# A change to a kernel

A Trainium2 kernel in raw Bass. Each change is traced through the code before it is run; then its result is given, and at the end why.

## The inputs

From the reference program:

~~~python
D_MODEL = 1024
BATCH = 1
SEQ = 1024
DEPTH = 1
N_META = 16
GRID_W = 64
BRANCH_W = D_MODEL // 2
D_MIX = 3 * BRANCH_W
NORM_EPS = 1e-6
NA_HD = 64
NA_HEADS = BRANCH_W // NA_HD
WIN_R = 8
WIN_C = 16
GLA_HEADS = 4
GLA_DV = BRANCH_W // GLA_HEADS
GLA_DK = GLA_DV // 2
GLA_KW = GLA_HEADS * GLA_DK
GLA_LR = 16
GLA_NORMALIZER = 16.0
GLA_CHUNK = 64
GLA_NORM_EPS = 1e-5
RW_N = 64
RW_HEADS = BRANCH_W // RW_N
RW_W_LORA = 64
RW_A_LORA = 64
RW_V_LORA = 32
RW_GN_EPS = 64e-5
CONV_W = 3
NA_COLS = 4 * BRANCH_W
GLA_COLS = 2 * GLA_KW + 2 * BRANCH_W + 2 * GLA_LR
RW_SHIFT_COLS = 3 * BRANCH_W + 2 * RW_W_LORA + 2 * RW_A_LORA
RW_COLS = RW_SHIFT_COLS + BRANCH_W
P_IN = NA_COLS + GLA_COLS + RW_COLS
_first_inputs = first_inputs
_narrow_inputs = first_inputs
DEPTH_2 = 2
N_MIXERS = 2
HEAD_DIM = 64
N_Q_HEADS = D_MODEL // HEAD_DIM
N_KV_HEADS = N_Q_HEADS // 4
GQA_GROUP = N_Q_HEADS // N_KV_HEADS
WINDOW = 128
BLOCK = 128
ROT_DIM = HEAD_DIM // 4
ROPE_THETA = 500000.0
def setup_inputs(seed=0):
    out = dict(first_inputs(seed))
    for name, value in second_inputs(seed + 1).items():
        if name != "x":
            out[name + "_2"] = value
    return out
def setup_inputs(seed=0):
    import zlib
    import numpy as np
    out = dict(_drawn_inputs(seed))
    spreads = {}
    factors = {'attn_sink_2': 64.0, 'lru_b_rgate_2': 55.421, 'lru_b_igate_2': 33.595}
    for name, (base, spread) in spreads.items():
        noise = np.random.default_rng([zlib.crc32(name.encode()), seed]).standard_normal(out[name].shape)
        drawn = base * np.exp(spread * noise) if base else spread * noise
        out[name] = __import__('jax').numpy.asarray(drawn.astype(out[name].dtype))
    for name, factor in factors.items():
        out[name] = (out[name] * factor).astype(out[name].dtype)
    return out
~~~

## The kernel

This version passes the check below. Parts that the changes do not touch are left out, as marked.

~~~python
from contextlib import ExitStack, contextmanager
import numpy as np
import concourse.bass as bass
from concourse import mybir
F32 = mybir.dt.float32
I32 = mybir.dt.int32
U32 = mybir.dt.uint32
ALU = mybir.AluOpType
ACT = mybir.ActivationFunctionType
AX = mybir.AxisListType
P = 128
D = 1024
KD = D // P
SEQ = 1024
META = 16
CH = 64
# ... lines 17 to 20 left out
NC = SEQ // CH
# ... lines 22 to 27 left out
HALF = (slice(0, 64), slice(64, 128))
# ... lines 29 to 36 left out
NE, FF, CAP = 16, 1024, 128
# ... lines 38 to 42 left out
        self.sem, self.n = sem, 0
    def up(self, by=1):
        self.n += by
        return self.sem, by
# ... lines 47 to 64 left out
    def sem(self, name):
        t = Tally(self.ctx.enter_context(self.nc.semaphore(f"{name}_{self.number}")))
        self.tallies.append(t)
        return t
# ... lines 69 to 82 left out
        st = Stage(k, sb, ctx)
        yield st
        st.restart()
def constants(k, sb):
# ... lines 87 to 93 left out
    def keep_where(ap, cols, base, col, part):
        gp.wait_ge(*done.now())
        gp.affine_select(out=ap, in_=ap, compare_op=ALU.is_ge, fill=0.0, base=base, pattern=[[col, cols]],
                         channel_multiplier=part).then_inc(*done.up())
# ... lines 98 to 113 left out
def block_one_norm(k, c, ps, io, hnT, sb):
    nc = k.nc
    with stage(k, sb) as st:
# ... lines 117 to 128 left out
        def sync(sp):
# ... lines 130 to 135 left out
            for i, at in enumerate((2 * BW, BW)):
                sp.dma_start(k.first[i][:, :, :], w3[:, :, at:at + P]).then_inc(*k.first_in[i].up(16))
# ... lines 138 to 157 left out
        def vector(ve):
            ve.memset(eps[:, :], 1e-6).then_inc(*eps_set.up())
            ve.wait_ge(g_in.sem, 16)
            for k in range(1, n + 2):
# ... lines 162 to 166 left out
                if k >= 2:
                    u, r = (k - 2) % 4, rows[k - 2]
                    ve.wait_ge(turned.sem, k - 1)
                    for half in range(2):
                        part = ps[2 * u + half][:, 0:512].rearrange("p (b t) -> p b t", b=4)[:, :, 0:r]
                        g = gcol[:, 4 * half:4 * half + 4].unsqueeze(2).broadcast_to([P, 4, r])
                        ve.tensor_tensor(hnT[:, 4 * half:4 * half + 4, col[k - 2]], part, g,
# ... lines 174 to 206 left out
def attention_branch(k, c, ps, io, hnT, mix, sb):
    nc = k.nc
    with stage(k, sb) as st:
# ... lines 210 to 248 left out
        V, K, Q, G = range(4)
# ... lines 250 to 255 left out
        at = {}
        for b, (kind, p) in enumerate(blocks):
            at[kind, p] = (b, sum(len(span_of[x]) for x, _ in blocks[:b]))
        turns_before = lambda s: 5 * sum(s > at[K, p][1] for p in range(NP))
# ... lines 260 to 265 left out
        def turn_bank(p, i):
            return ps[6 + (at[K, p][1] + 1 + 5 * p + i) % 2]
        def spans_done(b):
            kind, p = blocks[b]
            return at[kind, p][1] + len(span_of[kind])
# ... lines 271 to 283 left out
        def setup_gpsimd(gp):
            def select(ap, base, part, h, r, q):
                gp.wait_ge(*mask_built.now())
                gp.affine_select(out=ap, in_=ap, compare_op=ALU.is_ge, fill=NEG, base=base,
                                 pattern=[[0, h], [r, 4], [q, ap.shape[3]]], channel_multiplier=part).then_inc(*mask_built.up())
# ... lines 289 to 368 left out
        def span_free(pe, s):
            for p in range(NP):
                i = s - at[K, p][1] - 1
# ... lines 372 to 376 left out
        def project_tensor(pe, kind, p, lo, hi):
            b, s = at[kind, p]
# ... lines 379 to 391 left out
        def turn_tensor(pe, p, i):
            pe.wait_ge(*taken(at[V, p][1] + 2))
            if i < 2:
                pe.wait_ge(*taken(at[K, p][1] + i - 1))
# ... lines 396 to 401 left out
        def fill_tensor(pe, t, part):
            p = t // STEPS
            if p == NP - 1:
                lo = 2 * (t % STEPS) + part
                project_tensor(pe, G, p, lo, lo + 1)
                return
            lo = 8 * (t % STEPS) + 4 * part
            if lo < 24:
                project_tensor(pe, V, p + 1, lo, lo + 4)
            elif lo < 48:
# ... lines 412 to 417 left out
        def scores_tensor(pe, t):
            if t % STEPS == 0:
                pe.wait_ge(*taken(at[Q, t // STEPS][1] + 1))
# ... lines 421 to 475 left out
        def span_scalar(ac, kind, p, j):
            s = at[kind, p][1] + j
# ... lines 478 to 485 left out
            elif kind == K:
# ... lines 487 to 516 left out
        def gate_scalar(ac, p):
            for j in range(2):
                s = at[G, p][1] + j
# ... lines 520 to 558 left out
        def gate_vector(ve, p):
            for j in range(2):
                s = slice(512 * j, 512 * j + 512)
                ve.wait_ge(sig.sem, 2 * p + j + 1)
                ve.tensor_tensor(gate[:, p, s], bank_of(at[G, p][1] + j)[:, :], gate[:, p, s], ALU.mult).then_inc(*gated.up())
# ... lines 564 to 623 left out
def keep_masks(st, gp, done):
# ... lines 625 to 627 left out
    for d, at in ((0, 0), (1, CH - 1)):
        gp.memset(keep[:, d, :].rearrange("p (c t) -> p c t", t=CH)[:, :, at:at + 1], 0.0).then_inc(*done.up())
# ... lines 630 to 643 left out
def gla_branch(k, c, ps, io, hnT, mix, sb):
    nc = k.nc
    with stage(k, sb) as st:
# ... lines 647 to 650 left out
        gd, up = st.sb("gla_gd", [48, COLS]), st.sb("gla_up", [48, 2 * P])
# ... lines 652 to 658 left out
        S = [st.sb(f"gla_state{d}", [P, NC + 2, P]) for d in range(2)]
# ... lines 660 to 672 left out
        units = [("gd", 0, j, 0) for j in range(3)] + [("v", 0, j, 0) for j in range(2)]
        units += [("low", 0, j, d) for j in range(3) for d in range(2)]
        units += [("v", 0, j, 0) for j in range(2, 5)] + [("k", 0, j, 0) for j in range(3)] + [("q", 0, j, 0) for j in range(2)]
        units += [("low", 1, j, d) for j in range(3) for d in range(2)] + [("v", 1, j, 0) for j in range(5)]
        units += [("k", 1, j, 0) for j in range(3)] + [("q", 1, j, 0) for j in range(2)]
        units += [("sum", 0, j, h) for j in range(2) for h in range(2)]
        units += [("gate", p, j, h) for p in range(2) for h in range(2) for j in range(2)]
        units += [("sum", 1, j, h) for j in range(2) for h in range(2)]
        number = {name: u for u, name in enumerate(units)}
# ... lines 682 to 685 left out
        def claim(pe, *name):
            u = number[name]
            before = sum(reads(units[x]) for x in range(u % 3, u, 3))
# ... lines 689 to 694 left out
        def emptied_by(*name):
            u = number[name]
            return emptied[u % 3].sem, sum(reads(units[x]) for x in range(u % 3, u + 1, 3))
# ... lines 698 to 1031 left out
        def decay_vector(ve, p, j):
            n, first = len(chunks_of(j)), chunks_of(j)[0]
            for d in range(2):
                at = (1, NC)[d] if j == 0 else first + 1 - 2 * d
                ve.wait_ge(outer.sem, 2 * (5 * p + j) + d + 1)
                ve.wait_ge(ended.sem, 3 * p + 3)
                ve.tensor_tensor(S[d][:, at:at + n, :], ps[5 + d][:, 0:n * P].rearrange("p (c v) -> p c v", v=P),
# ... lines 1039 to 1129 left out
def rwkv_branch(k, c, ps, io, hnT, mix, sb):
    nc = k.nc
    with stage(k, sb) as st:
        PAIRS, GROUPS, FULL = 4, 5, 4
# ... lines 1134 to 1144 left out
        S, eps = st.sb("rw_state", [P, 2, CH]), st.sb("rw_eps", [P, 1])
        m_sc = [st.sb(f"rw_mask{d}", [P, P]) for d in range(2)]
        m_inv = [st.sb(f"rw_mask_inv{x}", [P, CH]) for x in range(2)]
        eye = st.sb("rw_eye", [P, CH])
        w3 = w_blocks(io["w_in"][0])
        s0 = slice(M0, COLS)
        g, small_in, small_done = st.sem("rw_setup"), st.sem("rw_small_in"), st.sem("rw_small_done")
        w_in = [st.sem(f"rw_w_in{i}") for i in range(3)]
        projected, copied, mixed_in, ranked, lora, tanhed = (st.sem(n) for n in (
            "projected", "raw_copied", "convolved", "low_rank", "lora", "tanhed"))
        padded, summed, excluded, grown, first_grown, ended, alpha_k, alpha_meta = (st.sem(n) for n in (
            "padded", "summed", "excluded", "grown", "first_grown", "ended", "alpha_k", "alpha_meta"))
        squared, totalled, capped, rooted, keyed, scaled_r, built = (st.sem(n) for n in (
            "squared", "totalled", "capped", "rooted", "keyed", "scaled_r", "kb_ar_built"))
        mixed_k, bonus_in, bonused, bonus_out, sig, gated = (st.sem(n) for n in (
            "mixed_k", "bonus_in", "bonus_summed", "bonus_out", "sigmoid", "gated"))
        scored, masked, p0_first, p0_made, inv_masked, eyed = (st.sem(n) for n in (
# ... lines 1162 to 1167 stand in the diff
        akv_made, akv_copied, w_made, w_copied, u_made, u0_copied, u1_copied = (st.sem(n) for n in (
            "akv_made", "akv_copied", "w_made", "w_copied", "u_made", "u0_copied", "u1_copied"))
        qp_first, q_made, p_made, ds_made, q_ready, p_ready, ds_ready = (st.sem(n) for n in (
            "qp_first", "q_made", "p_made", "ds_made", "q_ready", "p_ready", "ds_ready"))
        stepped, state, y_added = st.sem("stepped"), st.sem("state"), st.sem("y_added")
        n_sum, n_cent, n_sq, n_var, n_root, n_chain, n_done = (st.sem(n) for n in (
            "gn_sum", "gn_centred", "gn_squared", "gn_var", "gn_root", "gn_chain", "gn_done"))
        mix_out = st.sem("mix_out")
        class Lane:
            def __init__(self, G):
                t, n = work[G % 2], 1 if G % GROUPS == 0 else FULL
                self.G, self.n, self.p, self.q = G, n, G // GROUPS, G % GROUPS
                self.first = [0, 0] if self.q == 0 else [1 + FULL * (self.q - 1), 1 + NC - FULL * self.q]
                self.F = FULL * self.p + self.q - 1
                self.bank = ps[3 * (G % 2):3 * (G % 2) + 3]
                self.SC = t[:, 0:4 * n * P].rearrange("p (d h c t) -> p d h c t", d=2, h=2, t=P)
                self.KBT = t[:, 2048:2048 + 4 * n * CH].rearrange("p (h d c t) -> p h d c t", d=2, h=2, t=CH)
                self.VU = t[:, 3072:3072 + 4 * n * CH].rearrange("p (d h c t) -> p d h c t", d=2, h=2, t=CH)
                part = lambda i: t[:, 4096 + 512 * i:4096 + 512 * i + 2 * n * CH]
                tall = lambda i: part(i).rearrange("p (h c t) -> p h c t", h=2, t=CH)
                flat = lambda i: part(i).rearrange("p (d c t) -> p d c t", d=2, t=CH)
# ... lines 1189 to 1199 stand in the diff
                return slice(self.first[d], self.first[d] + self.n)
        K_ = lambda d: HALF[d]
        B_ = lambda d: HALF[1 - d]
        slot_k = lambda d: slice(CH * d, CH * d + CH)
        slot_b = lambda d: slice(CH - CH * d, 2 * CH - CH * d)
        sa, sr = slice(0, CH), slice(CH, 2 * CH)
        def temps(p):
            z, x = work[p % 2], work[1 - p % 2]
            return ([z[:, COLS * i:COLS * i + COLS] for i in range(4)], z[:, 4 * COLS:5 * COLS + 2], x[:, 0:COLS + 2],
                    [x[:, COLS + 2 + COLS * i:2 * COLS + 2 + COLS * i] for i in range(3)],
                    x[:, 4 * COLS + 2:4 * COLS + 2 + SEQ])
        def norm_tmp(p, i):
            return work[(p + 1) % 2][:, COLS + 512 * i:COLS + 512 * i + 512]
        keep = keep_masks(st, nc.gpsimd, g)
        def spans_done(p, block):
# ... lines 1215 to 1219 left out
        def setup_gpsimd(gp):
            def select(ap, n, base, col, part):
                gp.wait_ge(*g.now())
                gp.affine_select(out=ap, in_=ap, compare_op=ALU.is_ge, fill=0.0, base=base, pattern=[[col, n]],
                                 channel_multiplier=part).then_inc(*g.up())
# ... lines 1225 to 1259 left out
        def group_gpsimd(gp, G):
            L = Lane(G)
            gp.wait_ge(masked.sem, 4 * G + 4)
            for d in range(2):
                gp.tensor_tensor(L.TT[B_(d)], L.SC[B_(d), d, :, :, sa],
                                 eye[B_(d), :].unsqueeze(1).unsqueeze(1).broadcast_to([CH, 2, L.n, CH]),
# ... lines 1266 to 1341 left out
        def r_tensor(pe, p, j, lo=0, hi=KD):
            if lo == 0:
                if p == 0:
                    pe.wait_ge(copied.sem, 4 + j)
                elif j == 0:
                    pe.wait_ge(p_ready.sem, GROUPS * p)
                elif j == 1:
# ... lines 1349 to 1384 left out
        def scores_tensor(pe, G, d):
            L = Lane(G)
            if d == 0:
# ... lines 1388 to 1391 left out
                elif L.q == 1:
# ... lines 1393 to 1404 left out
        def powers_tensor(pe, G, second):
# ... lines 1406 to 1408 left out
            elif L.q >= 2:
                pe.wait_ge(q_ready.sem, 2 * (G - 1))
            for i in range(L.n):
                for h, d in (((1, 0), (0, 1)) if second else ((0, 0), (1, 1))):
                    x = pe.matmul(L.tall(2)[B_(d), h, i, :], AR[d][HALF[h], L.first[d] + i, sa],
                                  KB[d][HALF[h], L.first[d] + i, slot_b(d)])
            x.then_inc(*(p0_made if second else p0_first).up())
        def a_tensor(pe, G):
            L = Lane(G)
            pe.wait_ge(inv_masked.sem, G + 1)
            for i in range(L.n):
                for d in range(2):
                    x = pe.matmul(L.tall(2)[B_(d), :, i, :], AR[d][:, L.first[d] + i, sa], c["ident"][:, :])
# ... lines 1422 to 1430 left out
        def v_turn_tensor(pe, G):
            L = Lane(G)
            pe.wait_ge(a_copied.sem, G + 1)
            for i in range(L.n):
                for d in range(2):
                    at = CH * (L.first[d] + i)
                    x = pe.matmul(L.tall(2)[K_(d), :, i, :], v[:, at:at + CH], c["ident"][:, :])
            x.then_inc(*v_turned.up())
        def m0_t(L, d, h, i):
            return L.SC[B_(d), d, h, i, sa]
        def power(L, e, d, h, i):
            return L.M[e % 2][B_(d), h, i, :]
        def power_t(L, e, d, h, i):
            return m0_t(L, d, h, i) if e == 0 else L.MT[e][B_(d), h, i, :]
        def square_wait(pe, G, e):
            if e == 0:
                pe.wait_ge(inv_masked.sem, G + 1)
                pe.wait_ge(kb_copied.sem, 2 * G + 2)
                return
            pe.wait_ge(m_copied.sem, 5 * G + e)
            if e == 5:
                pe.wait_ge(m5_second.sem, G + 1)
            elif e == 1:
                pe.wait_ge(mt1_first.sem, G + 1)
                pe.wait_ge(mt1_copied.sem, G + 1)
            else:
                pe.wait_ge(mt_copied.sem, 3 * G + e - 1)
                if e > 2:
                    pe.wait_ge(mt_second.sem, 2 * G + e - 2)
        def square_unit(pe, L, e, h, i, side):
            for d in range(2):
                x = pe.matmul(L.tall(0)[side(d), h, i, :], power_t(L, e, d, h, i), power(L, e, d, h, i))
            return x
        def square_t_unit(pe, L, e, h, i, side):
            for d in range(2):
                x = pe.matmul(L.tall(1)[side(d), h, i, :], power(L, e, d, h, i), power_t(L, e, d, h, i))
            return x
        def inverse_wait(pe, G, e):
            if e == 1:
                pe.wait_ge(eyed.sem, 2 * G + 2)
                pe.wait_ge(akv_copied.sem, G + 1)
            else:
                pe.wait_ge(tt_added.sem, 5 * G + e - 1)
        def inverse_unit(pe, L, e, h, i):
            for d in range(2):
                x = pe.matmul(L.tall(2)[B_(d), h, i, :], power(L, e, d, h, i), L.TT[B_(d), h, i, :])
            return x
        def squares_tensor(pe, G, e):
            L = Lane(G)
            square_wait(pe, G, e)
            for h, i in L.units():
                x = square_unit(pe, L, e, h, i, B_)
# ... lines 1483 to 1488 stand in the diff
            for h, i in L.units():
                x = square_unit(pe, L, e, h, i, B_)
            x.then_inc(*m_made.up())
        def inverse_tensor(pe, G, e):
            L = Lane(G)
            inverse_wait(pe, G, e)
            for h, i in L.units():
                x = inverse_unit(pe, L, e, h, i)
            x.then_inc(*tt_made.up())
        def first_level_tensor(pe, G):
            L = Lane(G)
            square_tensor(pe, G, 1)
            for h, i in L.units():
                x = square_t_unit(pe, L, 1, h, i, B_)
            x.then_inc(*mt_made.up())
            inverse_tensor(pe, G, 1)
        def level_tensor(pe, G, e):
            squares_tensor(pe, G, e)
            if e:
                inverse_tensor(pe, G, e)
        def fourth_level_tensor(pe, G):
            L = Lane(G)
            square_wait(pe, G, 4)
            inverse_wait(pe, G, 4)
            for h, i in L.units():
                x = square_unit(pe, L, 4, h, i, K_)
                y = inverse_unit(pe, L, 4, h, i)
            x.then_inc(*m_made.up())
            y.then_inc(*tt_made.up())
        def last_level_tensor(pe, G):
            square_wait(pe, G, 5)
            inverse_tensor(pe, G, 5)
        def akv_unit(pe, L, h, i):
            for d in range(2):
                x = pe.matmul(L.tall(2)[B_(d), h, i, :], L.SC[K_(d), d, h, i, sa], L.VU[K_(d), d, h, i, :])
            return x
        def akv_tensor(pe, G):
            L = Lane(G)
            pe.wait_ge(v_copied.sem, 2 * G + 2)
            for h, i in L.units():
                x = akv_unit(pe, L, h, i)
            x.then_inc(*akv_made.up())
        def last_level_and_akv_tensor(pe, G):
            L, N = Lane(G - 1), Lane(G)
            square_wait(pe, G - 1, 5)
            inverse_wait(pe, G - 1, 5)
            pe.wait_ge(v_copied.sem, 2 * G + 2)
            old, new = L.units(), N.units()
            for u in range(len(new)):
                if u < len(old):
                    x = inverse_unit(pe, L, 5, *old[u])
                    if u == len(old) - 1:
                        x.then_inc(*tt_made.up())
                x = akv_unit(pe, N, *new[u])
            x.then_inc(*akv_made.up())
        def wu_unit(pe, L, b, h, i):
            for d in range(2):
                x = pe.matmul(L.tall(b)[K_(d), h, i, :], L.TT[B_(d), h, i, :], (L.aT, L.AKV)[b][B_(d), h, i, :])
            return x
        def wu_tensor(pe, G):
            L = Lane(G)
            pe.wait_ge(tt_added.sem, 5 * G + 5)
            for b, made in ((0, w_made), (1, u_made)):
                for h, i in L.units():
                    x = wu_unit(pe, L, b, h, i)
                x.then_inc(*made.up())
        def first_level_and_wu_tensor(pe, G):
            L, N = Lane(G - 1), Lane(G)
            old, new = L.units(), N.units()
            square_tensor(pe, G, 1)
            pe.wait_ge(tt_added.sem, 5 * (G - 1) + 5)
            for u in range(len(new)):
                x = square_t_unit(pe, N, 1, *new[u], B_)
                if u == len(new) - 1:
                    x.then_inc(*mt_made.up())
# ... lines 1564 to 1567 left out
            inverse_wait(pe, G, 1)
            for u in range(len(new)):
                x = inverse_unit(pe, N, 1, *new[u])
                if u == len(new) - 1:
                    x.then_inc(*tt_made.up())
# ... lines 1573 to 1576 left out
        def qpd_tensor(pe, G):
# ... lines 1578 to 1580 left out
            for second, (q_pairs, p_pairs) in enumerate(((across, along), (along, across))):
                if second:
                    pe.wait_ge(qp_first.sem, G + 1)
                for i in range(L.n):
                    for d, h in q_pairs:
                        q = pe.matmul(L.flat(2)[HALF[h], d, i, :], L.W[B_(d), h, i, :], L.SC[B_(d), d, h, i, sr])
                    for d, h in p_pairs:
                        x = pe.matmul(L.flat(0)[HALF[h], d, i, :], L.W[B_(d), h, i, :], L.KBT[B_(d), h, d, i, :])
# ... lines 1589 to 1613 left out
        s_bank = ps[6][:, 0:2 * CH].rearrange("p (d t) -> p d t", d=2)
        def chain_tensor(pe, G, i):
            L = Lane(G)
            if i == 0:
                pe.wait_ge(q_ready.sem, 2 * G + 2)
                pe.wait_ge(p_ready.sem, G + 1)
                pe.wait_ge(state.sem, states(G - 1, 3))
                pe.wait_ge(y_added.sem, 4 * L.F + 2)
            else:
                pe.wait_ge(state.sem, states(G, i - 1))
            at = (i, L.n - 1 - i)
            for d in range(2):
                for h in range(2):
                    pe.matmul(s_bank[HALF[h], d, :], L.P1[HALF[h], d, at[d], :], S[HALF[h], d, :])
                    x = pe.matmul(y_bank[HALF[1 - h], d, at[d], :], S[HALF[h], d, :], L.Q[HALF[h], d, at[d], :])
            x.then_inc(*stepped.up())
# ... lines 1630 to 1636 stand in the diff
                if new:
                    lora_tensor(pe, p, range(6, 12))
                chain_tensor(pe, G - 1, 1)
                fourth_level_tensor(pe, G)
                chain_tensor(pe, G - 1, 2)
            if new:
                k_tensor(pe, p, 0)
            if old:
                chain_tensor(pe, G - 1, 3)
                last_level_tensor(pe, G)
            if new:
                k_tensor(pe, p, 1)
            if old:
                wu_tensor(pe, G)
            if new:
# ... lines 1652 to 1654 left out
            elif new:
# ... lines 1656 to 1676 left out
        def tensor(pe):
            for i in range(2):
                block_tensor(pe, i, ps[3 * i:3 * i + 3], enumerate(SPANS))
            for p in range(PAIRS):
# ... lines 1681 to 1693 left out
                for q in range(GROUPS):
                    G = GROUPS * p + q
                    level_tensor(pe, G, 0)
                    if q:
                        last_level_and_akv_tensor(pe, G)
                        first_level_and_wu_tensor(pe, G)
                    else:
                        gate_tensor(pe, p, 11, 12)
                        akv_tensor(pe, G)
                        gate_tensor(pe, p, 12, 13)
                        first_level_tensor(pe, G)
                        gate_tensor(pe, p, 13, 15)
                    level_tensor(pe, G, 2)
                    if q:
                        qpd_tensor(pe, G - 1)
                    else:
# ... lines 1710 to 1718 stand in the diff
                    scores_tensor(pe, G + 1, 1)
                    powers_tensor(pe, G + 1, True)
                    if q >= 2:
                        chain_tensor(pe, G - 1, 1)
                    fourth_level_tensor(pe, G)
                    if q >= 2:
                        chain_tensor(pe, G - 1, 2)
                    a_tensor(pe, G + 1)
                    kb_tensor(pe, G + 1)
                    if q >= 2:
                        chain_tensor(pe, G - 1, 3)
                    v_turn_tensor(pe, G + 1)
            between_tensor(pe, PAIRS)
        def copy_raw(ac, raw, bank, first, counted):
            for j, (col, n) in enumerate(SPANS):
                ac.wait_ge(projected.sem, first + j + 1)
                ac.activation(raw[:, 1 + col:1 + col + n], bank[j][:, 0:n], ACT.Copy).then_inc(*counted.up())
        def lora_scalar(ac, p):
            bank, (sig0, _, sig1, _) = Lane(GROUPS * p).bank, temps(p)[0]
            for i in range(12):
# ... lines 1739 to 1744 left out
                elif j == 0:
# ... lines 1746 to 1756 left out
            ends, out = by_chunk(csum), dec[p % 2][d]
            if d == 0:
                ac.activation(out[:, :], ends[:, :, CH - 1], ACT.Exp, scale=-DECAY).then_inc(*ended.up())
            else:
                ac.activation(out[:, 0:1], ends[:, 0:1, CH - 1], ACT.Exp, scale=-DECAY).then_inc(*ended.up())
                ac.activation(out[:, 1:], ends[:, 1:, 0], ACT.Exp, scale=-DECAY).then_inc(*ended.up())
        def alpha_scalar(ac, p, d):
            excl, col = temps(p)[0][2 * d], slice(p, p + 1)
            ac.wait_ge(excluded.sem, 2 * p + d + 1)
            ac.activation(AR[d][:, :, sa], by_chunk(excl), ACT.Exp, scale=-DECAY).then_inc(*first_grown.up())
            ac.wait_ge(first_grown.sem, 2 * p + d + 1)
            ac.wait_ge(lora.sem, 12 * p + 12)
            ac.wait_ge(alpha_meta.sem, 2 * p + 2)
            ac.activation(by_chunk(excl), KB[d][:, :, slot_b(d)], ACT.Identity, bias=vec["one_k_a"][:, col],
                          scale=vec["k_a"][:, col]).then_inc(*alpha_k.up())
# ... lines 1772 to 1784 stand in the diff
                ac.activation(L.MT[e][B_(0)], L.tall(1)[K_(0)], ACT.Copy).then_inc(*(mt1_first if e == 1 else mt_copied).up())
        def front_scalar(ac, G):
            L = Lane(G)
            ac.wait_ge(a_turned.sem, G + 1)
            ac.activation(L.aT, L.tall(2), ACT.Copy).then_inc(*a_copied.up())
            ac.wait_ge(kb_turned.sem, G + 1)
            for h in range(2):
                ac.activation(L.KBT[:, h], L.flat(h), ACT.Copy).then_inc(*kb_copied.up())
            ac.wait_ge(v_turned.sem, G + 1)
            for d in range(2):
                ac.activation(L.VU[K_(d), d], L.tall(2)[K_(d)], ACT.Copy).then_inc(*v_copied.up())
        def akv_scalar(ac, G):
            L = Lane(G)
            ac.wait_ge(akv_made.sem, G + 1)
            if G >= 2:
                ac.wait_ge(state.sem, states(G - 2, 3))
            ac.activation(L.AKV, L.tall(2), ACT.Copy).then_inc(*akv_copied.up())
        def wu_scalar(ac, G):
            L = Lane(G)
            ac.wait_ge(w_made.sem, G + 1)
            for d in range(2):
                ac.activation(L.W[B_(d)], L.tall(0)[K_(d)], ACT.Copy).then_inc(*w_copied.up())
            ac.wait_ge(u_made.sem, G + 1)
            ac.activation(L.VU[B_(0), 0], L.tall(1)[K_(0)], ACT.Copy).then_inc(*u0_copied.up())
        def norm_root_scalar(ac, p):
            for i in range(2):
                t = norm_tmp(p, i)
                ac.wait_ge(n_var.sem, 2 * p + i + 1)
                ac.activation(t, ps[6 + i][:, :], ACT.Ln, bias=eps[:, 0:1], scale=1.0 / CH).then_inc(*n_root.up())
                ac.wait_ge(*n_root.now())
                ac.activation(t, t, ACT.Exp, scale=-0.5).then_inc(*n_root.up())
        def between_scalar(ac, p):
            G, old, new = GROUPS * p - 1, p > 0, p < PAIRS
            if new:
                _, raw_z, raw_x, (kx, kk, nrm), _ = temps(p)
# ... lines 1820 to 1826 stand in the diff
                lora_scalar(ac, p)
            if old:
                m_scalar(ac, G, 5)
            if old and new:
                ac.preload_act_table_set("natural_log_exp_and_others")
                grow_scalar(ac, p, 0)
            if old:
                wu_scalar(ac, G)
            if new:
                copy_raw(ac, raw_z, zb, spans_done(p, 0) - 3, copied)
            if new and not old:
                lora_scalar(ac, p)
                ac.preload_act_table_set("natural_log_exp_and_others")
                grow_scalar(ac, p, 0)
            if new:
                grow_scalar(ac, p, 1)
# ... lines 1843 to 1870 left out
        def scalar(ac):
# ... lines 1872 to 1878 left out
            for p in range(PAIRS):
                between_scalar(ac, p)
                front_scalar(ac, GROUPS * p)
                gate_scalar(ac, p, 0)
                for q in range(GROUPS):
                    G = GROUPS * p + q
                    m_scalar(ac, G, 1)
                    mt_scalar(ac, G, 1)
                    akv_scalar(ac, G)
                    m_scalar(ac, G, 2)
                    mt_scalar(ac, G, 2)
                    if q:
                        wu_scalar(ac, G - 1)
                    m_scalar(ac, G, 3)
                    mt_scalar(ac, G, 3)
                    if q == 0:
                        gate_scalar(ac, p, 1)
# ... lines 1896 to 1902 stand in the diff
        def convolve(ve, out, blk, raw, copies):
            tap = lambda i: conv[:, i, blk:blk + 1]
            ve.wait_ge(copied.sem, copies)
            ve.tensor_scalar(out[:, s0], raw[:, 1 + M0:1 + COLS], tap(1), None, ALU.mult).then_inc(*mixed_in.up())
            ve.wait_ge(*mixed_in.now())
            ve.scalar_tensor_tensor(out[:, s0], raw[:, M0:COLS], tap(0), out[:, s0], ALU.mult, ALU.add).then_inc(*mixed_in.up())
            ve.wait_ge(*mixed_in.now())
            ve.scalar_tensor_tensor(out[:, s0], raw[:, 2 + M0:2 + COLS], tap(2), out[:, s0], ALU.mult,
                                    ALU.add).then_inc(*mixed_in.up())
        def sums_vector(ve, p, d):
            sig_, csum = temps(p)[0][2 * d:2 * d + 2]
            ve.wait_ge(lora.sem, 12 * p + 5 + d)
            ve.wait_ge(padded.sem, 8 * p + 4)
            for ins in chunk_sums(ve, csum, sig_, keep, d):
                ins.then_inc(*summed.up())
        def masks_vector(ve, G, d):
            L = Lane(G)
            mask = m_sc[1 if d and L.q else 0]
            ve.wait_ge(scored.sem, 2 * G + d + 1)
            for h in range(2):
                ve.tensor_tensor(L.SC[:, d, h], L.bank[h][:, 0:L.n * P].rearrange("p (c t) -> p c t", t=P),
                                 mask[:, :].unsqueeze(1).broadcast_to([P, L.n, P]), ALU.mult).then_inc(*masked.up())
        def powers_vector(ve, G):
            L = Lane(G)
            ve.wait_ge(p0_made.sem, G + 1)
            ve.tensor_tensor(L.part(0).rearrange("p (u t) -> p u t", t=CH),
# ... lines 1929 to 1937 stand in the diff
            ve.wait_ge(m_made.sem, 5 * G + 5)
# ... lines 1939 to 1945 stand in the diff
            ve.wait_ge(u_made.sem, G + 1)
            ve.tensor_copy(L.VU[B_(1), 1], L.tall(1)[K_(1)]).then_inc(*u1_copied.up())
        def qpd_vector(ve, G):
            L = Lane(G)
            ve.wait_ge(q_made.sem, G + 1)
            for d in range(2):
                ve.tensor_tensor(L.Q[:, d], L.flat(2)[:, d], AR[d][:, L.cols(d), sr], ALU.add).then_inc(*q_ready.up())
            ve.wait_ge(p_made.sem, G + 1)
            ve.tensor_tensor(L.part(5).rearrange("p (u t) -> p u t", t=CH),
                             L.bank[0][:, 0:2 * L.n * CH].rearrange("p (u t) -> p u t", t=CH),
                             eye[:, :].unsqueeze(1).broadcast_to([P, 2 * L.n, CH]), ALU.add).then_inc(*p_ready.up())
            ve.wait_ge(ds_made.sem, G + 1)
            ve.wait_ge(ended.sem, 3 * (L.p + 1))
            for d in range(2):
                ve.tensor_tensor(L.ds[:, d], L.flat(1)[:, d],
# ... lines 1961 to 1964 left out
        def chain_vector(ve, G, i):
# ... lines 1966 to 1970 left out
            at = (i, L.n - 1 - i)
            ve.wait_ge(stepped.sem, FULL * L.F + i + 1)
            ve.wait_ge(ds_ready.sem, 2 * G + 2)
            for d in range(2):
                ve.scalar_tensor_tensor(S[:, d, :], s_bank[:, d, :],
                                        dec[L.p % 2][d][:, L.first[d] + at[d]:L.first[d] + at[d] + 1], L.ds[:, d, at[d], :],
                                        ALU.mult, ALU.add).then_inc(*state.up())
        def y_vector(ve, G, chained):
# ... lines 1979 to 1985 left out
            for d in range(2):
                part = y[:, (L.first[d] - 1) * CH:(L.first[d] - 1 + FULL) * CH]
                bank = ps[7][:, 256 * d:256 * d + 256]
                if L.q <= 2 and not chained:
                    ve.tensor_copy(part, bank).then_inc(*y_added.up())
                    continue
                ve.wait_ge(y_added.sem, y_added.n - d)
                if chained:
                    ve.tensor_tensor(part[HALF[0]], bank[HALF[1]], part[HALF[0]], ALU.add)
                    ve.tensor_tensor(part[HALF[1]], bank[HALF[0]], part[HALF[1]], ALU.add).then_inc(*y_added.up())
                else:
                    ve.tensor_tensor(part, bank, part, ALU.add).then_inc(*y_added.up())
# ... lines 1998 to 2004 left out
            ve.wait_ge(alpha_k.sem, 2 * p + d + 1)
            ve.wait_ge(mixed_in.sem, 6 + 9 * p + 3)
            ve.wait_ge(padded.sem, 8 * p + 8)
            ve.tensor_tensor(excl, kx, excl, ALU.mult).then_inc(*mixed_k.up())
        def norm_vector(ve, p, i):
            col = lambda n: vec[n][:, p:p + 1]
            s, tmp = slice(512 * i, 512 * i + 512), norm_tmp(p, i)
            ve.wait_ge(n_root.sem, 4 * p + 2 * i + 2)
            ve.scalar_tensor_tensor(y[:, s], y[:, s], col("ln_g"), tmp, ALU.mult, ALU.mult).then_inc(*n_chain.up())
            ve.wait_ge(*n_chain.now())
            ve.scalar_tensor_tensor(y[:, s], y[:, s], col("ln_b"), bonus[:, s], ALU.add, ALU.add).then_inc(*n_chain.up())
            ve.wait_ge(*n_chain.now())
            ve.tensor_tensor(y[:, s], y[:, s], gate[:, s], ALU.mult).then_inc(*n_done.up())
        def between_vector(ve, p):
            G, old, new = GROUPS * p - 1, p > 0, p < PAIRS
# ... lines 2020 to 2027 stand in the diff
                tt_vector(ve, G, 4)
                chain_vector(ve, G - 1, 2)
                if new:
                    sums_vector(ve, p, 0)
                chain_vector(ve, G - 1, 3)
                y_vector(ve, G - 1, True)
                tt_vector(ve, G, 5)
                if new:
                    sums_vector(ve, p, 1)
                u_vector(ve, G)
            elif new:
                ve.wait_ge(padded.sem, 8)
            if old:
                qpd_vector(ve, G)
            if new:
# ... lines 2043 to 2088 left out
            elif old:
# ... lines 2090 to 2103 left out
        def vector(ve):
# ... lines 2105 to 2111 left out
            for p in range(PAIRS):
# ... lines 2113 to 2122 left out
                for q in range(GROUPS):
                    G = GROUPS * p + q
                    mt_vector(ve, G, 1)
                    if q:
                        tt_vector(ve, G - 1, 5)
                    tt_vector(ve, G, 1)
                    if q:
                        u_vector(ve, G - 1)
                    else:
                        gate_vector(ve, p, 0)
                    mt_vector(ve, G, 3)
                    tt_vector(ve, G, 2)
                    if q:
                        qpd_vector(ve, G - 1)
                    if q == 0:
                        gate_vector(ve, p, 1)
                    if q == 1:
# ... lines 2140 to 2148 stand in the diff
                    powers_vector(ve, G + 1)
                    if q >= 2:
                        chain_vector(ve, G - 1, 1)
                    m5_vector(ve, G)
                    tt_vector(ve, G, 4)
                    if q >= 2:
                        chain_vector(ve, G - 1, 2)
                        chain_vector(ve, G - 1, 3)
                        y_vector(ve, G - 1, True)
            between_vector(ve, PAIRS)
        setup_gpsimd(nc.gpsimd)
        gpsimd(nc.gpsimd)
        sync(nc.sync)
        tensor(nc.tensor)
        scalar(nc.scalar)
        vector(nc.vector)
# ... lines 2165 to 2191 left out
def block_one_out(k, ps, io, mix, X, sb):
    nc = k.nc
    with stage(k, sb) as st:
# ... lines 2195 to 2227 left out
        def tensor(pe):
            def product(t, h, b):
                at, cols = slice(t * P, (t + 1) * P), slice(512 * h, 512 * h + 512)
                src = mix_first[:, at] if b == 0 else first[:, b, at] if t < TOGETHER else xt[t % 2][:, b, :]
# ... lines 2232 to 2293 left out
def transpose_x(nc, c, ps, X, xT, st, x_in=None):
    turned, even, odd = st.sem("x_turned"), st.sem("x_even_copied"), st.sem("x_odd_copied")
    def part(i):
# ... lines 2297 to 2311 left out
    def scalar(ac):
        for i in range(0, 2 * NT, 2):
            ac.wait_ge(turned.sem, i + 1)
            ac.activation(*part(i), ACT.Copy).then_inc(*even.up())
    def vector(ve):
        for i in range(1, 2 * NT, 2):
            ve.wait_ge(turned.sem, i + 1)
            ve.tensor_copy(*part(i)).then_inc(*odd.up())
# ... lines 2320 to 2322 left out
def windowed_attention(k, c, ps, io, X, mix, sb):
    nc = k.nc
    with stage(k, sb) as st:
# ... lines 2326 to 2368 left out
        def setup_gpsimd(gp):
# ... lines 2370 to 2372 left out
            for base, col, part in ((0, 1, -1), (2 * P, -1, 1)):
                gp.wait_ge(*g.now())
                gp.affine_select(out=mask[:, :], in_=mask[:, :], compare_op=ALU.is_ge, fill=NEG, base=base,
                                 pattern=[[col, 3 * P]], channel_multiplier=part).then_inc(*g.up())
# ... lines 2377 to 2402 left out
        def part(m):
# ... lines 2404 to 2413 left out
        def product_tensor(pe, s, lo, hi):
            m = ORDER[s]
            t = m // 2
            if lo == 0:
# ... lines 2418 to 2423 left out
                elif s >= 4:
# ... lines 2425 to 2430 left out
        def turn_tensor(pe, s):
# ... lines 2432 to 2436 left out
            elif s >= 2:
# ... lines 2438 to 2467 left out
        def cos_vector(ve, s):
            ve.wait_ge(raw_copied.sem, s + 1)
            ve.tensor_tensor(part(ORDER[s]), raw[:, side(s)], cos[:, tokens_of(s)], ALU.mult).then_inc(*cosined.up())
        def sin_vector(ve, s):
# ... lines 2472 to 2475 left out
            ve.tensor_tensor(part(ORDER[s]), part(ORDER[s]), tmp[:, side(s)], ALU.add).then_inc(*rotated.up())
# ... lines 2477 to 2661 left out
def lru(k, c, ps, io, X, mix, sb):
    nc = k.nc
    with stage(k, sb) as st:
# ... lines 2665 to 2863 left out
        def vector(ve):
# ... lines 2865 to 2890 left out
            for n in range(N):
# ... lines 2892 to 2904 left out
                for u, (x, z) in enumerate(lanes):
                    at = 0 if z == 0 else SEQ - 1
                    back = slice(0, SEQ) if z == 0 else slice(SEQ - 1, None, -1)
                    ve.wait_ge(rooted.sem, 4 * n + u + 1)
                    ve.memset(rr[u][:, at:at + 1], 1.0).then_inc(*first.up())
# ... lines 2910 to 2954 left out
def moe(k, c, ps, io, layer, X, rows, out, sb):
    nc = k.nc
    with stage(k, sb) as st:
# ... lines 2958 to 2964 left out
        at, atf = st.sb("m_top_at", [NE, CAP], U32), st.sb("m_top_at_float", [NE, CAP])
# ... lines 2966 to 3018 left out
        def tensor(pe):
            pe.matmul(ps[7][:, 0:P], c["ones"][:, :], c["before"][:, :]).then_inc(*placed.up())
            for k in range(NT + 2):
# ... lines 3022 to 3044 left out
                if k >= 2:
# ... lines 3046 to 3049 left out
                    elif k >= 4:
# ... lines 3051 to 3246 left out
        def vector(ve):
            ve.tensor_reduce(aff[:, 0, NE:], c["after"][:, :], AX.X, ALU.add).then_inc(*numbered.up())
# ... lines 3249 to 3280 left out
            def round_of_eight(i):
# ... lines 3282 to 3285 left out
                ve.max_index(at[:, s], top[:, s], affT[:, :]).then_inc(*topped.up())
# ... lines 3287 to 3333 left out
            ve.tensor_copy(atf[:, :], at[:, :]).then_inc(*topped.up())
# ... lines 3335 to 3498 left out
def rope_tables():
# ... lines 3500 to 3503 left out
    for h in (0, 64):
        for i in range(rot // 2):
            for at in (h + i, h + i + rot // 2):
                cos[at], sin[at] = np.cos(angle[i]), np.sin(angle[i])
# ... lines 3508 to 3531 left out
~~~

## The check

Each version is built for the chip and then run in the instruction-level simulator with its race detector on. The run must end, and the outputs must be finite and agree with the reference within bounds. A version can fail by a data race, a semaphore race, a deadlock, NaN or inf, wrong values, a read of memory that it has not written, or a refusal by the build. The simulator fills memory that was never written with NaN and refuses most reads of bytes that still belong to an earlier tile.

## Change 1, to the kernel above

~~~diff
--- before.py
+++ after.py
@@ -1162,6 +1162,7 @@
             "scored", "masked", "inv_first", "inv_made", "inv_masked", "eyed"))
         a_turned, a_copied, kb_turned, kb_copied, v_turned, v_copied = (st.sem(n) for n in (
             "a_turned", "a_copied", "kb_turned", "kb_copied", "v_turned", "v_copied"))
+        third_made = st.sem("third_made")
         m_made, m_copied, mt_made, mt1_copied, mt_copied, tt_made, tt_added = (st.sem(n) for n in (
             "m_made", "m_copied", "mt_made", "mt1_copied", "mt_copied", "tt_made", "tt_added"))
         mt1_first, mt_second, m5_second = (st.sem(n) for n in ("mt1_first_half", "mt_second_half", "m5_second_half"))
@@ -1189,11 +1190,16 @@
                 self.M, self.MT = (tall(0), tall(1)), (None, tall(4), tall(5), tall(4), tall(5))
                 self.TT, self.aT, self.AKV, self.W = tall(2), tall(3), tall(6), tall(0)
                 self.Q, self.P1, self.ds = flat(4), flat(5), flat(6)
-                self.part = part
+                self.part, self.t = part, t
             def tall(self, i):
                 return self.bank[i][:, 0:2 * self.n * CH].rearrange("p (h c t) -> p h c t", h=2, t=CH)
             def flat(self, i):
                 return self.bank[i][:, 0:2 * self.n * CH].rearrange("p (d c t) -> p d c t", d=2, t=CH)
+            def side_by_side(self, h, i):
+                at = CH * (h * self.n + i)
+                return self.t[:, 5120:7168].rearrange("p (x m) -> p x m", x=2)[:, :, at:at + CH]
+            def pairs(self, h):
+                return self.bank[1 + h][:, 0:self.n * P].rearrange("p (c x t) -> p c x t", x=2, t=CH)
             def units(self):
                 return [(h, i) for i in range(self.n) for h in range(2)]
             def cols(self, d):
@@ -1483,6 +1489,16 @@
                 y = square_t_unit(pe, L, e, h, i, K_)
             x.then_inc(*m_made.up())
             y.then_inc(*mt_made.up())
+        def third_level_tensor(pe, G):
+            L = Lane(G)
+            square_wait(pe, G, 3)
+            inverse_wait(pe, G, 3)
+            for h, i in L.units():
+                x = square_unit(pe, L, 3, h, i, K_)
+                for d in range(2):
+                    y = pe.matmul(L.pairs(h)[B_(d), i], power(L, 3, d, h, i), L.side_by_side(h, i)[B_(d)])
+            x.then_inc(*m_made.up())
+            y.then_inc(*third_made.up())
         def square_tensor(pe, G, e):
             L = Lane(G)
             square_wait(pe, G, e)
@@ -1630,7 +1646,7 @@
         def between_tensor(pe, p):
             G, old, new = GROUPS * p - 1, p > 0, p < PAIRS
             if old:
-                level_tensor(pe, G, 3)
+                third_level_tensor(pe, G)
                 if new:
                     lora_tensor(pe, p, range(0, 6))
                 chain_tensor(pe, G - 1, 0)
@@ -1710,9 +1726,8 @@
                         gate_tensor(pe, p, 15, 16)
                     if q == GROUPS - 1:
                         break
-                    squares_tensor(pe, G, 3)
+                    third_level_tensor(pe, G)
                     scores_tensor(pe, G + 1, 0)
-                    inverse_tensor(pe, G, 3)
                     powers_tensor(pe, G + 1, False)
                     if q >= 2:
                         chain_tensor(pe, G - 1, 0)
@@ -1772,13 +1787,21 @@
         def m_scalar(ac, G, e):
             L = Lane(G)
             ac.wait_ge(m_made.sem, 5 * G + e)
-            if e == 5:
+            if e == 4:
+                for d in range(2):
+                    x = ac.activation(L.M[0][B_(d)], L.tall(0)[K_(d)], ACT.Copy)
+                x.then_inc(*m_copied.up())
+            elif e == 5:
                 ac.activation(L.M[1][B_(0)], L.tall(0)[K_(0)], ACT.Copy).then_inc(*m_copied.up())
             else:
                 ac.activation(L.M[e % 2], L.tall(0), ACT.Copy).then_inc(*m_copied.up())
+        def mt4_scalar(ac, G):
+            L = Lane(G)
+            ac.wait_ge(third_made.sem, G + 1)
+            ac.activation(L.MT[4][:, 0], L.pairs(0)[:, :, 1], ACT.Copy).then_inc(*mt_copied.up())
         def mt_scalar(ac, G, e):
             L = Lane(G)
-            ac.wait_ge(mt_made.sem, 4 * G + e)
+            ac.wait_ge(mt_made.sem, 3 * G + e)
             if e == 2:
                 ac.activation(L.MT[e], L.tall(1), ACT.Copy).then_inc(*mt_copied.up())
             else:
@@ -1819,8 +1842,8 @@
                 _, raw_z, raw_x, (kx, kk, nrm), _ = temps(p)
                 zb, xb = Lane(GROUPS * p).bank, Lane(GROUPS * p + 1).bank
             if old:
+                mt4_scalar(ac, G)
                 m_scalar(ac, G, 4)
-                mt_scalar(ac, G, 4)
             if new:
                 ac.wait_ge(padded.sem, 8 * p + 4)
             if old and new:
@@ -1895,8 +1918,8 @@
                         gate_scalar(ac, p, 1)
                     if q == GROUPS - 1:
                         break
+                    mt4_scalar(ac, G)
                     m_scalar(ac, G, 4)
-                    mt_scalar(ac, G, 4)
                     m_scalar(ac, G, 5)
                     front_scalar(ac, G + 1)
             between_scalar(ac, PAIRS)
@@ -1929,9 +1952,19 @@
                              L.bank[2][:, 0:2 * L.n * CH].rearrange("p (u t) -> p u t", t=CH),
                              m_inv[1 if L.q else 0][:, :].unsqueeze(1).broadcast_to([P, 2 * L.n, CH]),
                              ALU.mult).then_inc(*inv_masked.up())
+        def mt4_vector(ve, G):
+            L = Lane(G)
+            ve.wait_ge(third_made.sem, G + 1)
+            ve.tensor_copy(L.MT[4][:, 1], L.pairs(1)[:, :, 1]).then_inc(*mt_second.up())
+        def tt3_vector(ve, G):
+            L = Lane(G)
+            ve.wait_ge(third_made.sem, G + 1)
+            ve.tensor_tensor(L.TT[:, 1], L.pairs(1)[:, :, 0], L.TT[:, 1], ALU.add)
+            ve.wait_ge(mt_copied.sem, 3 * G + 3)
+            ve.tensor_tensor(L.TT[:, 0], L.pairs(0)[:, :, 0], L.TT[:, 0], ALU.add).then_inc(*tt_added.up())
         def mt_vector(ve, G, e):
             L = Lane(G)
-            ve.wait_ge(mt_made.sem, 4 * G + e)
+            ve.wait_ge(mt_made.sem, 3 * G + e)
             ve.tensor_copy(L.MT[e][B_(1)], L.tall(1)[K_(1)]).then_inc(*(mt1_copied if e == 1 else mt_second).up())
         def m5_vector(ve, G):
             L = Lane(G)
@@ -1939,7 +1972,7 @@
             ve.tensor_copy(L.M[1][B_(1)], L.tall(0)[K_(1)]).then_inc(*m5_second.up())
         def tt_vector(ve, G, e):
             L = Lane(G)
-            ve.wait_ge(tt_made.sem, 5 * G + e)
+            ve.wait_ge(tt_made.sem, 4 * G + (e if e < 3 else e - 1))
             ve.tensor_tensor(L.part(2), L.bank[2][:, 0:2 * L.n * CH], L.part(2), ALU.add).then_inc(*tt_added.up())
         def u_vector(ve, G):
             L = Lane(G)
@@ -2020,8 +2053,8 @@
             if new:
                 (excl0, _, excl1, _), raw_z, raw_x, (kx, kk, nrm), tmp = temps(p)
             if old:
-                mt_vector(ve, G, 4)
-                tt_vector(ve, G, 3)
+                mt4_vector(ve, G)
+                tt3_vector(ve, G)
                 chain_vector(ve, G - 1, 0)
                 chain_vector(ve, G - 1, 1)
                 m5_vector(ve, G)
@@ -2140,9 +2173,9 @@
                         chain_vector(ve, G - 1, 0)
                     if q == GROUPS - 1:
                         break
-                    mt_vector(ve, G, 4)
+                    mt4_vector(ve, G)
                     masks_vector(ve, G + 1, 0)
-                    tt_vector(ve, G, 3)
+                    tt3_vector(ve, G)
                     if q >= 2:
                         chain_vector(ve, G - 1, 0)
                     masks_vector(ve, G + 1, 1)
~~~

### Trace

1. The diff, hunk by hunk.
- New semaphore `third_made`.
- `Lane` gains `t`, `side_by_side(h, i)` (columns 5120:7168 of `t`, split in two) and `pairs(h)` (bank `1 + h`, shape c, x, t).
- New `third_level_tensor`: squares into bank 0 on side `K_`, paired matmuls into banks 1 and 2; increments `m_made`, `third_made`.
- `between_tensor` and `tensor` call it in place of level 3's `squares_tensor` and `inverse_tensor`.
- `m_scalar` gains an `e == 4` branch; new `mt4_scalar`; `mt_made` stride 4 becomes 3.
- `between_scalar` and `scalar`: `mt4_scalar` before `m_scalar(ac, G, 4)`.
- New `mt4_vector`, `tt3_vector`; `mt_made` stride 3; `tt_made` wait becomes `4 * G + ...`.
- `between_vector` and `vector` call them.

2. Layout of `side_by_side`. `part(i)` starts at 4096 + 512i, so TT = `tall(2)` at 5120, aT at 5632, `tall(4)` at 6144, `tall(5)` at 6656. Halves of 1024: x=0 starts at 5120 (TT), x=1 at 6144 (`MT[3]` = `tall(4)`). `at = CH * (h * n + i)` matches `(h c t)`; for n=4, h=1, i=3 it is 448:512, and for n=1, h=1 it is 64:128. The moving operand is [64, 2, 64], the x step 1024 elements inside the row. Output `pairs(h)[B_(d), i]` is [64, 2, 64] contiguous; n·P = 512 fp32 fills one bank, the most one bank holds. Operands are SBUF, output PSUM.

3. Arithmetic. x=0 is `power(3).T @ TT`, the same as `inverse_unit(e=3)`. x=1 is `power(3).T @ MT[3]`, the same as `square_t_unit(e=3)`, now landing on `B_(d)`. Both d together cover 128 partitions, so `MT[4][:, 0]` from `pairs(0)[:, :, 1]` and `TT[:, 0]` from `pairs(0)[:, :, 0]` need no partition shift; h=1 likewise. `square_unit(..., K_)` lands on `K_(d)`, and the new branch copies `tall(0)[K_(d)]` to `M[0][B_(d)]`, where `power(4)` reads. The first half of `squares_tensor` and the old loop head are left out.

4. Counts per group G.
- `m_made`: levels 0, 1, 2, third, fourth: 5, and `5G + 4` is the third level.
- `mt_made`: levels 0, 1, 2: 3. G=0 waits 1, 2, 3; G=19 waits 58, 59, 60, total 60.
- `tt_made`: e = 1, 2, 4, 5: 4; waits 4G+1, +2, +3, +4. TensorE order is tt1(G), tt2, tt4, tt5 (in `last_level_and_akv_tensor(G+1)` or `last_level_tensor`), then tt1(G+1).
- `tt_added`: e1, e2, `tt3_vector`, e4, e5: 5.
- `mt_copied`: e=2, e=3, `mt4_scalar`: 3, so `3G + 3` is `mt4_scalar`, as `square_wait(4)` needs.
- `mt_second`: e=3 and `mt4_vector`: 2.
All agree.

5. Inputs of `third_level_tensor`. `square_wait(3)`: `m_copied` 5G+3, `mt_copied` 3G+2, `mt_second` 2G+1; `inverse_wait(3)`: `tt_added` 5G+2. These cover M[1], both halves of MT[3], TT. Write-after-read: bank 0 last read by `m_scalar(3)`, bank 1 by both MT3 copies, bank 2 by `tt_vector(2)`; each has its wait. Banks belong to `G % 2`, so `qpd` of G−1 uses the other three.

6. PSUM readers after the third level. Bank 1: ScalarE `mt4_scalar`, then VectorE's second add, behind `ve.wait_ge(mt_copied.sem, 3 * G + 3)`. Bank 2: VectorE only. Bank 0: ScalarE only, after `m_made` 5G+4. That increment sits on the last unit's `x`; the two matmuls after it (h=1) write bank 2, not bank 0. No two engines meet in one bank.

7. Do two row tiles write one bank at once? For d=0 the operands start at partition 64 and the `pairs(h)` outputs go to 64..127; for d=1, partitions 0..63. The Trainium skill, "PSUM — Partial Sum Buffer", states that the collision between different row tiles arises in one bank × quadrant. In each bank here, one row tile always writes the same half: in `pairs(h)` row tile `B_(d)` writes `B_(d)`, in bank 0 it writes `K_(d)`. The earlier writers of these banks are behind the waits in step 5. The quadrants stay apart.

8. `fourth_level_tensor` overwrites bank 0 and bank 2. Bank 0: `m_copied` 5G+4 rides on the second of two activations in `m_scalar(4)`; the first, reading `tall(0)[K_(0)]` and writing `M[0][B_(0)]`, has no increment. Bank 2: `tt_added` 5G+3 rides on the second add of `tt3_vector`, while the first add reads bank 2 and writes `TT[:, 1]` without one. Is that ordered? The Trainium skill, "PSUM — Partial Sum Buffer", calls the ScalarE and VectorE queues strict FIFO and says attached increments fire on completion. The printed `y_vector` rests on the same order in its chained pair, and both pairs here touch disjoint bytes, so no same-engine read-after-write arises. `mt4_vector`'s read of bank 2 is closed by `mt_second` 2G+2.

9. Same-engine and SBUF hazards.
- `tt3_vector` reads TT written by `tt_vector(2)`: chain `tt_added` 5G+2 → TensorE → `third_made` G+1, which VectorE waits on.
- TT is rewritten only after `third_made`, on the last matmul; the Trainium skill, "TensorE: Matmul & The Clock Gate", states matmuls finish in program order.
- `MT[4]` = `tall(5)` aliases `MT[2]`, read at level 2, before `third_made`. It also aliases `P1`, written by `qpd_vector` much later and read by chains of G−2, already behind `mt_scalar(2)`.
- `M[0]` overwritten at e=4 was last read at level 2, before `m_made` 5G+4. It aliases `W`, written later by `wu_scalar`.
- `tt_vector(4)` reads TT after `tt_made` 4G+3, which follows `tt_added` 5G+3.
- Each VectorE add takes one PSUM input and one SBUF input.

10. Bank 1 reuse afterwards. The fourth level does not touch it. `wu_unit` b=1 waits `tt_added` 5G+5, which follows the add on bank 1 on VectorE, itself after `mt4_scalar`. In `between_tensor`, `lora_tensor` uses `Lane(GROUPS * p).bank`, G+1's banks, and the chain uses `ps[6]` and the y bank.

11. Removed waits. `inverse_wait(3)` moved ahead of `scores_tensor(G + 1, 0)`. Does `scores_tensor` lose anything? It gains an earlier wait. `powers_tensor(G + 1, False)` still follows that wait. The waits of `scores_tensor` are left out.

12. Deadlock. TensorE now needs `tt_added` 5G+2 before scores of G+1. VectorE issues `tt_vector(2)` after `mt_vector(3)`, needing only level 2, which precedes. `mt4_scalar` needs only `third_made`; ScalarE work before it (`mt_scalar(3)`, `gate_scalar(p, 1)` at q=0) depends on TensorE work issued earlier. `tt3_vector` follows `masks_vector(G + 1, 0)`, which needs scores d=0, issued right after the third level. `scores_tensor(G + 1, 1)` waits on masks that follow `tt3_vector` at most, whose waits are met by then. For G=4 and G=19 in `between_*`, `mt4_scalar` comes first and the order matches. No cycle forms.

13. Weighing. Counts, layouts and bank ownership all agree, and no fault was followed to a failure. The riskiest new access is VectorE's read of bank 1 in `tt3_vector` beside ScalarE's, closed by `ve.wait_ge(mt_copied.sem, 3 * G + 3)`; next are the two un-incremented first instructions of step 8, resting on queue order. A race report there is the remaining possibility; the forecast is a pass.

Verdict before the run: it passes the check (chance of passing: 80 in 100).

### Result

The version passed the check.

## Why change 1 passed

A near version failed with a data race:

~~~text
PsumBankConflict: PSUM bank conflict (core 0): DVE READ(bank1) and the earlier Activation READ(bank1) both use PSUM bank 1, partitions 0-31, and nothing orders them: the earlier instruction is Activation instruction #545 and engine DVE is only synchronized with Activation instructions through #542.
Prior Instruction I-14474 : ACT Activation wait:S[third_made_5]>=1 out=[dt.float32@rw_lane0_5_set+6656:[[7680, 128], [1, 64]]] in=[dt.float32@bank1_set+64:[[512, 128], [1, 64]], 0, 1, 0] func=ActivationFunctionType.Copy  update:S[mt_copied_5]++1
[cut]
~~~

From that version to this one:

~~~diff
--- before.py
+++ after.py
@@ -1843,6 +1843,6 @@
                 zb, xb = Lane(GROUPS * p).bank, Lane(GROUPS * p + 1).bank
             if old:
+                mt4_scalar(ac, G)
                 m_scalar(ac, G, 4)
-                mt4_scalar(ac, G)
             if new:
                 ac.wait_ge(padded.sem, 8 * p + 4)
@@ -1919,6 +1919,6 @@
                     if q == GROUPS - 1:
                         break
+                    mt4_scalar(ac, G)
                     m_scalar(ac, G, 4)
-                    mt4_scalar(ac, G)
                     m_scalar(ac, G, 5)
                     front_scalar(ac, G + 1)
@@ -1960,7 +1960,7 @@
             L = Lane(G)
             ve.wait_ge(third_made.sem, G + 1)
-            for h in range(2):
-                x = ve.tensor_tensor(L.TT[:, h], L.pairs(h)[:, :, 0], L.TT[:, h], ALU.add)
-            x.then_inc(*tt_added.up())
+            ve.tensor_tensor(L.TT[:, 1], L.pairs(1)[:, :, 0], L.TT[:, 1], ALU.add)
+            ve.wait_ge(mt_copied.sem, 3 * G + 3)
+            ve.tensor_tensor(L.TT[:, 0], L.pairs(0)[:, :, 0], L.TT[:, 0], ALU.add).then_inc(*tt_added.up())
         def mt_vector(ve, G, e):
             L = Lane(G)
~~~

The change puts two readers on the same partitions of PSUM bank 1. The paired matmul writes `L.pairs(h)`, which is `self.bank[1 + h]`. For h=0, ScalarE's `mt4_scalar` reads `L.pairs(0)[:, :, 1]` and VectorE's `tt3_vector` reads `L.pairs(0)[:, :, 0]`, both over all 128 partitions, and both are released by `third_made`.

The rule comes from the Trainium skill, "PSUM — Partial Sum Buffer": two different engines on one bank and quadrant at once collide, read against read included, even on disjoint columns. The message applies the same rule.

In the near version, `tt3_vector` waited only on `third_made` and looped `for h in range(2)`, so its h=0 add read bank 1 unordered against ScalarE. The message names the ScalarE side: I-14474 waits `third_made` >= 1, reads `bank1_set+64` (x=1, 64 columns, so n=1, G=0), writes `+6656` (`MT[4]`, 4096 + 5·512) and updates `mt_copied`. That is `mt4_scalar`. The VectorE instruction is cut; it is likely that h=0 add.

The passing version closes this with `ve.wait_ge(mt_copied.sem, 3 * G + 3)`, the third `mt_copied` increment of the group, made by `mt4_scalar`. The h=1 add can go before that wait because only VectorE reads bank 2. Moving `mt4_scalar` ahead of `m_scalar(ac, G, 4)` only brings that increment earlier; the wait with the old order was not run.

On a chip. No chip run of this version is shown, and a pass in the simulator leaves that open.

The trace in hindsight. Step 6 decided it: it found ScalarE and VectorE both reading bank 1 and closed the pair with `ve.wait_ge(mt_copied.sem, 3 * G + 3)`, the wait the near version lacked. Step 4's counts (5, 3, 4, 5, 3, 2) hold on recount. Two sentences of the trace are false, and neither bears on the verdict. Step 3 says that the first half of `squares_tensor` and its loop head are left out, but the kernel prints them and the diff's context lines print the rest. Step 12 says that `scores_tensor(G + 1, 1)` waits at most on masks that follow `tt3_vector`. The masks that follow it are `masks_vector(ve, G + 1, 1)`, which itself waits on `scored` for d=1, so such a wait would deadlock; any masks that those scores wait on come before `tt3_vector`.

The run settles step 8's doubt for the simulator only: the two first instructions without increments drew no race report. Steps 11 and 12 rested on the left-out waits of `scores_tensor`, and step 12 also on the left-out `gate_scalar`.

To carry over. When fusing two matmuls puts both results into one PSUM bank, list every engine that reads that bank and check that a semaphore orders those that share a quadrant against each other. A shared wait on the producer does not order two readers, even on disjoint columns.
